# A change to a kernel

A Trainium2 kernel in raw Bass. Each change is traced through the code before it is run; then its result is given, and at the end why.

## The inputs

From the reference program:

~~~python
D_MODEL = 1024
BATCH = 1
SEQ = 512
DEPTH = 2
N_A_LAYERS = DEPTH // 2
N_B_LAYERS = DEPTH - N_A_LAYERS
Q_BLOCK = 128
NEG_INF = -1e30
NORM_EPS = 1e-6
NSA_HEADS = 16
NSA_GROUPS = 4
NSA_HPG = NSA_HEADS // NSA_GROUPS
NSA_DH = 64
CMP_BLOCK = 32
CMP_STRIDE = 16
CMP_HIDDEN = 256
SLC_BLOCK = 64
SLC_TOP = 16
WINDOW = 512
FORCE_SCORE = 1e4
NSA_IN_WIDTH = NSA_HEADS * NSA_DH + 6 * NSA_GROUPS * NSA_DH + 3 * NSA_HEADS
MLA_HEADS = 8
QK_NOPE = 128
QK_ROPE = 64
MLA_V = 128
Q_LORA = 384
KV_LORA = 256
ROPE_THETA = 10000.0
FFN_HIDDEN = -(-8 * D_MODEL // (3 * 256)) * 256
_gather_bg = jax.vmap(jax.vmap(lambda src, idx: src[idx]))
N_MIXERS = 2
N_GDN_LAYERS = (DEPTH + N_MIXERS - 1) // N_MIXERS
N_GLA_LAYERS = DEPTH // N_MIXERS
CHUNK = 64
CONV_K = 4
GDN_HEADS = 8
GDN_DK = 128
GDN_DV = 256
GDN_KEY = GDN_HEADS * GDN_DK
GDN_VAL = GDN_HEADS * GDN_DV
GDN_QKV = 2 * GDN_KEY + GDN_VAL
GDN_IN = GDN_QKV + GDN_VAL + 2 * GDN_HEADS
GLA_HEADS = 4
GLA_DK = 128
GLA_DV = 256
def setup_inputs(seed=0):
    out = dict(first_inputs(seed))
    for name, value in second_inputs(seed + 1).items():
        if name != "x":
            out[name + "_2"] = value
    return out
def setup_inputs(seed=0):
    import zlib
    import numpy as np
    out = dict(_drawn_inputs(seed))
    spreads = {}
    factors = {'a_attn_norm': 3.999,
     'a_q_norm': 8.0,
     'a_kcmp_norm': 8.0,
     'a_kslc_norm': 8.0,
     'a_kwin_norm': 8.0,
     'a_cmp_pos_k': 8.0,
     'a_cmp_pos_v': 5.612,
     'a_cmp_k_b1': 8.0,
     'a_cmp_v_b1': 8.0,
     'kv_norm': 8.0,
     'kv_c_norm': 8.0,
     'kv_k_norm': 8.0,
     'b_attn_norm': 8.0,
     'b_q_a_norm': 8.0,
     'b_q_norm': 8.0,
     'gdn_norm_w_2': 8.0,
     'gla_b_gk_2': 6.682,
     'gla_norm_w_2': 8.0}
    for name, (base, spread) in spreads.items():
        noise = np.random.default_rng([zlib.crc32(name.encode()), seed]).standard_normal(out[name].shape)
        drawn = base * np.exp(spread * noise) if base else spread * noise
        out[name] = jnp.asarray(drawn.astype(out[name].dtype))
    for name, factor in factors.items():
        out[name] = (out[name] * factor).astype(out[name].dtype)
    return out
~~~

## The kernel

This version passes the check below. Parts that the changes do not touch are left out, as marked.

~~~python
from contextlib import ExitStack
import numpy as np
import concourse.bass as bass
from concourse import mybir
P = 128
F32, F32R = mybir.dt.float32, mybir.dt.float32r
ALU = mybir.AluOpType
ACT = mybir.ActivationFunctionType
AX_X = mybir.AxisListType.X
T = 512
D = 1024
TT = T // P
DC = D // P
BIG = 3e32
HEADS, GROUPS, DH = 16, 4, 64
# ... lines 16 to 71 left out
def build_in(nc, io, ctx):
# ... lines 73 to 175 left out
    NPAIR = HEADS // 2
# ... lines 177 to 179 left out
    qT = take(NPAIR, T)
# ... lines 181 to 214 left out
    blocks = [flat2(pcT[:, :, :]).rearrange("p (c n) -> p c n", c=CMPC), flat2(qT[:, NPAIR // 2:, :]).rearrange("p (c n) -> p c n", c=CMPC)]
    bias_first = [var[:, :], bias_pair0]
    bias_later = [[plain[:, 6 + odd, :] for plain in (hT, h_raw)] for odd in range(2)]
    STEP_PIECES = [[(0, 0), (2, 0)], [(3, 0)], [(1, 0), (1, 1)], [(3, 1)], [(0, 1), (2, 1)]]
    PAIR_STEPS = len(STEP_PIECES)
    STEPS = NPAIR * PAIR_STEPS
    POOL_STEPS = 6
# ... lines 222 to 246 left out
        before = [u for u in range(w) if TURNS[u][2] == TURNS[w][2]]
# ... lines 248 to 283 left out
    def pair_step(v):
        pair, rest = divmod(v, PAIR_STEPS)
# ... lines 286 to 293 left out
    for two in range(2, STEPS, 2):
        SHARED += [(SCORE, v) for v in (two + 2, two + 3) if v < STEPS] + [(TURN, two), (TURN, two + 1)]
# ... lines 296 to 307 left out
    def ops_before(v):
        return sum(2 * len(STEP_PIECES[u % PAIR_STEPS]) for u in range(v))
# ... lines 310 to 347 left out
    def pe_nsa(pe):
# ... lines 349 to 514 left out
        def turn(v):
# ... lines 516 to 519 left out
            for ab in range(2):
                if v < POOL_STEPS:
                    pe.wait_ge(S("n_weighted_pool"), 2 * v + ab + 1)
                elif ab == 0:
                    pe.wait_ge(S("n_weighted"), v - POOL_STEPS + 1)
                else:
                    pe.wait_ge(S("n_weighted_pool"), POOL_STEPS + v + 1)
# ... lines 527 to 529 left out
        def values(v):
            pair, pieces = pair_step(v)
            bank = 6 + pair % 2
            if v % PAIR_STEPS == 0:
# ... lines 534 to 567 left out
        for v in range(2, STEPS, 2):
            if v + 2 < STEPS:
# ... lines 570 to 581 left out
        values(STEPS - 1)
# ... lines 583 to 590 left out
        for q in range(4):
# ... lines 592 to 594 left out
            if q == 0:
                pe.wait_ge(S("n_o_split"), NPAIR - 1)
                for n in range(2):
                    out(n, range(DC - 1))
                pe.wait_ge(S("n_o_split"), NPAIR)
# ... lines 600 to 608 left out
    def act_nsa(act):
# ... lines 610 to 754 left out
        def upper_o(pair):
            act.wait_ge(S("n_valued"), (pair + 1) * PAIR_STEPS)
# ... lines 757 to 764 left out
        for v in range(STEPS):
            if v == 1:
                exps(3)
            if 2 <= v < STEPS - 2:
# ... lines 769 to 774 left out
            if v % PAIR_STEPS == 1 and v > 1:
                upper_o(v // PAIR_STEPS - 1)
# ... lines 777 to 782 left out
        upper_o(NPAIR - 1)
        nsa_passed(act_panels)
    def dve_nsa(dve, link):
# ... lines 786 to 875 left out
        def head_bias(pair, ab):
            slope = float(np.float32(2.0 ** (-8.0 * (2 * pair + ab + 1) / HEADS)))
            nc.vector.tensor_scalar(bias_of(pair)[ab], alibi, slope, None, ALU.mult).then_inc(S("n_head_bias"), 1)
# ... lines 879 to 928 left out
        nc.vector.tensor_scalar(kcmp_st, ps[:, 4, PIECE:PIECE + P], kc_sum, None, ALU.mult).then_inc(S("n_kcmp_vector"), 1)
        await_turned(dve, "kcmp")
        by_group = lambda out: out[:, :, :].rearrange("p (g a) d -> p g a d", a=2)
        for half in range(2):
            last = nc.vector.tensor_scalar(by_group(kbd)[:, :, half, :], ps[:, turn_bank("kcmp"), 0:P].rearrange("p (g j) -> p g j", g=GROUPS),
                                           V("kcmp_norm"), mask_k[:, half:half + 1], ALU.mult, ALU.mult)
        last.then_inc(S("n_read_d"), 1)
        dve.wait_ge(S("n_kcmp_product"), 2)
        for half in range(2):
            last = nc.vector.tensor_scalar(by_group(vbd)[:, :, half, :], ps[:, 5, PIECE:PIECE + KV_COLS].rearrange("p (g d) -> p g d", g=GROUPS),
                                           mask_v[:, half:half + 1], None, ALU.mult)
        last.then_inc(S("n_kcmp_vector"), 1)
        cmp_bias(0)
        normed(N_Q[1])
        inverse(N_Q[1])
        stage_queries(N_Q[1], 0)
        stage_queries(N_Q[1], 1)
        cmp_weights(0)
        save_queries(N_Q[1], 0)
        save_queries(N_Q[1], 1)
        head_bias(0, 0)
        head_bias(0, 1)
        cmp_bias(1)
        normed(N_Q[2])
        inverse(N_Q[2])
        stage_queries(N_Q[2], 0)
        stage_queries(N_Q[2], 1)
        cmp_weights(1)
        save_queries(N_Q[2], 0)
        save_queries(N_Q[2], 1)
        def biased(v):
            pair, pieces = pair_step(v)
            if v % PAIR_STEPS == 0:
                dve.wait_ge(S("n_head_bias"), 2 * pair + 2)
            if v == 2:
                dve.wait_ge(S("n_reduced"), 2 * len(N_NORMED))
            if v >= NB:
                dve.wait_ge(S("n_turned"), v - NB + 1)
            wait_apart(dve, "n_scores", v + 1)
            k = 0
            for t, br, at, n in pieces:
                for ab in range(2):
                    nc.vector.tensor_tensor_reduce(out=prob[v % NB][:, ab, at:at + n], in0=ps[:, BANKS_OF[SCORE, v] + ab, at:at + n], in1=bias_of(pair)[ab][:, T - n:T],
                                                   scale=1.0, scalar=3e38, op0=ALU.add, op1=ALU.min,
                                                   accum_out=pmin[v % NB][:, k:k + 1]).then_inc(S("n_biased"), 1)
                    k += 1
        def inverse_sums(v):
            dve.wait_ge(S("n_exp"), ops_before(v + 1))
            sums = psum[v % NB][:, 0:2 * len(pair_step(v)[1])]
            nc.vector.reciprocal(sums, sums).then_inc(S("n_inv"), 1)
        def weighted(v):
            pair, pieces = pair_step(v)
            b = v % NB
            inverse_sums(v)
            dve.wait_ge(S("n_inv"), v + 1)
            for k, (t, br, at, n) in enumerate(pieces):
                gate = 2 * pair * 3 + 1 + br
                last = nc.vector.tensor_scalar(prob[b][:, 0, at:at + n], prob[b][:, 0, at:at + n], psum[b][:, 2 * k:2 * k + 1], gates[:, t, gate:gate + 1],
                                               ALU.mult, ALU.mult)
            last.then_inc(S("n_weighted"), 1)
        def lower_out(n):
            slot, i = nsa_slot(N_OUT + n // 4)
            dve.wait_ge(S("n_upper"), uppers.index(N_OUT) + n + 1)
            rows = slice(n % 4 * 4, n % 4 * 4 + 4)
            low(lo_ring[slot][:, rows, :], ring[slot][:, rows, :], hi_ring[slot][:, rows, :]).then_inc(split[slot] if n % 4 == 3 else S("out_lower"), 1)
        def lower_o(pair):
            dve.wait_ge(S("n_o_upper"), pair + 1)
            low(h_lo[:, pair, :], ps[:, 6 + pair % 2, :], h_hi[:, pair, :]).then_inc(S("n_o_split"), 1)
        biased(0)
        biased(1)
        reduce(N_Q[3], 0)
        inverse_sums(0)
        reduce(N_Q[3], 1)
        variance(N_Q[3])
        inverse_sums(1)
        inverse(N_Q[3])
        stage_queries(N_Q[3], 0)
        stage_queries(N_Q[3], 1)
        biased(2)
        cmp_bias(2)
# ... lines 1009 to 1020 stand in the diff
                cmp_weights(2)
            if v == 3:
# ... lines 1023 to 1030 stand in the diff
        def out_ready(n):
            if n % 2:
                dve.wait_ge(used[nsa_slot(N_OUT + n // 2)[0]], nsa_slot(N_OUT + n // 2)[1] + 2)
            else:
                dve.wait_ge(S("n_out"), n // 2 + 1)
        nsa_passed(dve_panels)
        dve_ffn_start(dve, link, "ffn0", "ffn_norm0", out_ready)
    uppers = [N_VC, N_KSL, N_KW, N_VSL, N_VW, N_Q0, N_Q[1], N_Q[2], N_Q[3]] + [N_OUT + q for q in range(4)]
    def pool_nsa(pool):
        def lower(p):
            slot, i = nsa_slot(p)
            wait_apart(pool, "n_upper", uppers.index(p) + 1)
            low(lo_ring[slot][:, :, :], ring[slot][:, :, :], hi_ring[slot][:, :, :], nc.gpsimd).then_inc(split[slot], 1)
        for p in (N_KW, N_VSL, N_VW, N_Q0):
            lower(p)
        for p in N_Q[2:]:
            lower(p)
        def weighted(v, ab):
            pair, pieces = pair_step(v)
            b = v % NB
            for k, (t, br, at, n) in enumerate(pieces):
                gate = (2 * pair + ab) * 3 + 1 + br
                last = nc.gpsimd.tensor_scalar(prob[b][:, ab, at:at + n], prob[b][:, ab, at:at + n], psum[b][:, 2 * k + ab:2 * k + ab + 1],
                                               gates[:, t, gate:gate + 1], ALU.mult, ALU.mult)
            last.then_inc(S("n_weighted_pool"), 1)
        for v in range(STEPS):
            pool.wait_ge(S("n_inv"), v + 1)
            if v < POOL_STEPS:
                weighted(v, 0)
            weighted(v, 1)
    fresh(AFTER_SPLIT)
    KQ, HT = DC // 2, T // 2
    BLOCK_COLS = KQ * P
    X11, X21, X22, U1, T2, T3, T4 = range(7)
    def wide(pair):
        return [flat2(part[:, :, :]) for part in pair]
    def piece(pair, n):
        return [part[:, n * KQ * HT:(n + 1) * KQ * HT].rearrange("p (k t) -> p k t", k=KQ) for part in pair]
    def tiles(plain):
        return [plain[:, n * T:(n + 1) * T] for n in range(plain.shape[1] // T)]
    upper_half, lower_half = wide((hT, h_hi)), wide((h_raw, h_lo))
    late_x = [wide(take(DC, T, parts=True)) for _ in range(2)]
    ahead6 = take(6 * KQ * HT, parts=True)
    fresh(AFTER_SPLIT)
    all14 = take(14 * KQ * HT, parts=True)
    six = take(6, T)
    ffn_silu = [take(T) for _ in range(2)]
    late_sums = take(4, BLOCK_COLS, parts=True)
    ffn_u2, ffn_y, ffn_p5, ffn_c22 = [take(HT) for _ in range(4)]
    first_hi = take(T, parts=True)[1]
    ffn_x = {"ffn0": (late_x[0][1], late_x[1][1]), "ffn1": (upper_half[1], lower_half[1])}
    ffn_x = {f: [part.rearrange("p (k t) -> p k t", k=DC) for part in parts] for f, parts in ffn_x.items()}
    ffn_act = {"ffn0": tiles(late_x[0][0]) + tiles(late_x[1][0]), "ffn1": tiles(upper_half[0]) + tiles(lower_half[0])}
    ffn_act = {f: [six[:, n, :] for n in range(6)] + later for f, later in ffn_act.items()}
    low_of = {"ffn0": {X11: (ahead6, 0), U1: (ahead6, 1), X21: (ahead6, 2), X22: (ahead6, 3), T2: (upper_half, 0), T3: (upper_half, 1), T4: (upper_half, 2)},
              "ffn1": {X11: (all14, 8), U1: (all14, 9), X21: (all14, 10), X22: (all14, 11), T2: (all14, 0), T3: (all14, 1), T4: (all14, 2)}}
    high_of = {"ffn0": {X11: (ahead6, 4), X21: (ahead6, 5), X22: (lower_half, 0), U1: (lower_half, 1), T2: (lower_half, 2), T3: (lower_half, 3), T4: (upper_half, 3)},
               "ffn1": {X11: (all14, 12), X21: (all14, 13), X22: (all14, 3), U1: (all14, 4), T2: (all14, 5), T3: (all14, 6), T4: (all14, 7)}}
    x_plain = {f: [piece(*low_of[f][x])[0] for x in range(7)] for f in low_of}
    x_low = {f: [piece(*low_of[f][x])[1] for x in range(7)] for f in low_of}
    x_high = {f: [piece(*high_of[f][x])[1] for x in range(7)] for f in high_of}
    x_by_halves = {"ffn0": (ahead6[0], 0), "ffn1": (all14[0], 8)}
    def act_parts(f, n):
        hi, lo = [flat2(part[f][(X11, X21)[n // 2]]) for part in (x_high, x_low)]
        cols = slice(n % 2 * T, (n % 2 + 1) * T)
        return hi[:, cols], lo[:, cols]
    def first_parts(f):
        return first_hi, late_sums[1][:, 0, :]
    ffn_total, ffn_square = six[:, 1, :], [six[:, 2 + n, :] for n in range(2)]
    FFN_DOWN = FC // 2
    PLAIN_PANELS = 3
    SUMS_SLOT = 1
    GU_SLOTS = {"ffn0": (3, 0, 2), "ffn1": (0, 2, 3)}
    DOWN_SLOTS = {"ffn0": (0, 2, 3, 1), "ffn1": (2, 3, 0, 1)}
    GU_BANKS = [(0, 1), (2, 3), (4, 5)]
    Y_BANK, SUM_BANK = 6, 7
    def gu_slot(f, b):
        return GU_SLOTS[f][b % 3]
    def gu_count(f, slot):
        return sum(gu_slot(f, b) == slot for b in range(FC))
# ... lines 1111 to 1997 left out
    def dve_mla(dve, link, lower):
# ... lines 1999 to 2129 left out
        def biased(v):
            pair, t, n = m_step(v)
            wait_apart(dve, "m_scores", v + 1)
            if v >= 3:
                wait_apart(dve, "m_prob_turned", v - 2)
            for ab in range(2):
                last = nc.vector.tensor_tensor_reduce(out=mprob[v % 3][:, ab, 0:n], in0=ps[:, 2 * (v % 2) + ab, 0:n], in1=causal[:, T - n:T], scale=1.0, scalar=3e38,
                                                      op0=ALU.add, op1=ALU.min, accum_out=mmin[v % 3][:, ab:ab + 1])
            link(last)
            nc.vector.tensor_tensor(mbias[v % 3], mmin[v % 3], q_inv[:, t, 2 * pair:2 * pair + 2], ALU.mult).then_inc(S("m_biased"), 1)
        def weighted(v):
            pair, t, n = m_step(v)
            dve.wait_ge(S("m_exp"), v + 1)
            link(nc.vector.reciprocal(msum[v % 3], msum[v % 3]))
            for ab in range(2):
                last = nc.vector.tensor_scalar(mprob[v % 3][:, ab, 0:n], mprob[v % 3][:, ab, 0:n], msum[v % 3][:, ab:ab + 1], None, ALU.mult)
            last.then_inc(S("m_weighted"), 1)
# ... lines 2147 to 2159 left out
        biased(0)
        save(5 * TT + 2)
        biased(1)
        query_scale(1)
        save(5 * TT + 3)
        for v in range(M_STEPS):
            weighted(v)
            if v + 2 < M_STEPS:
                biased(v + 2)
# ... lines 2169 to 3820 left out
    before = p[:, None] <= p[None, :]
# ... lines 3822 to 3921 left out
~~~

## The check

Each version is built for the chip and then run in the instruction-level simulator with its race detector on. The run must end, and the outputs must be finite and agree with the reference within bounds. A version can fail by a data race, a semaphore race, a deadlock, NaN or inf, wrong values, a read of memory that it has not written, or a refusal by the build. The simulator fills memory that was never written with NaN and refuses most reads of bytes that still belong to an earlier tile. The race detector takes semaphore waits and drains, with what follows from them, as order. Queue order serves between TensorE's matmuls and transposes, except in the row-tile case below; on another engine it does not order a compute instruction's write after an earlier compute instruction's read, whatever the distance. It also counts as data races, when nothing orders them, two engines on one PSUM bank and 32-partition quadrant, reads included; two matmuls from different row tiles of one tiling mode into one bank and quadrant; and two Pool instructions in which different Q7 cores both read or both write the same 16 partitions, the cores being counted from each operand's start partition. A wait on an engine's compute instruction covers its earlier compute instructions. Most reads of SBUF or PSUM bytes last written under another tensor's name are refused, padding included.

## Change 1, to the kernel above

~~~diff
--- before.py
+++ after.py
@@ -1009,12 +1009,17 @@
         save_queries(N_Q[3], 0)
         save_queries(N_Q[3], 1)
         for v in range(1, STEPS):
-            if v >= POOL_STEPS:
-                weighted(v)
-            if v + 2 < STEPS:
-                biased(v + 2)
-            if v + 1 < min(POOL_STEPS, STEPS):
-                inverse_sums(v + 1)
+            if v == 1:
+                biased(3)
+            elif v % 2 == 0:
+                for u in (v, v + 1):
+                    if u >= POOL_STEPS:
+                        weighted(u)
+                    else:
+                        inverse_sums(u)
+                for u in (v + 2, v + 3):
+                    if u < STEPS:
+                        biased(u)
             if v % PAIR_STEPS == 2 and v > 2:
                 lower_o(v // PAIR_STEPS - 1)
             if v == 1:
@@ -1023,8 +1028,11 @@
                 cmp_bias(3)
             if v == 4:
                 cmp_weights(3)
-            if v % PAIR_STEPS in (1, 2) and v // PAIR_STEPS + 1 < NPAIR:
-                head_bias(v // PAIR_STEPS + 1, v % PAIR_STEPS - 1)
+            if v == 1:
+                head_bias(1, 0)
+                head_bias(1, 1)
+            elif v >= PAIR_STEPS and v % PAIR_STEPS < 2 and v // PAIR_STEPS + 1 < NPAIR:
+                head_bias(v // PAIR_STEPS + 1, v % PAIR_STEPS)
             if v in OUT_PIECE_AT:
                 lower_out(OUT_PIECE_AT.index(v))
         lower_o(NPAIR - 1)
~~~

### Trace

1. The diff, hunk by hunk, all in `dve_nsa`:
   - Hunk 1 regroups `biased` (reads PSUM score banks and `bias_of`, writes `prob`, `pmin`; increments `n_biased`), `weighted` (`prob`, `psum`; `n_weighted`) and `inverse_sums` (`psum`; `n_inv`) into pairs on even v. At v=1 only `biased(3)` remains.
   - Hunk 2 moves `head_bias` (writes `bias_of(pair)`; increments `n_head_bias`). Pair 1 is made wholly at v=1, later pairs at v%5 of 0 and 1 instead of 1 and 2.
   - There are no new tensors, shapes, banks or operands.

2. Constants. NPAIR = 16//2 = 8, PAIR_STEPS = 5, STEPS = 40, POOL_STEPS = 6. NB, `bias_of` and most PE and ACT lines are left out.

3. Is each step still issued exactly once and in order?
   - Prelude: `biased(0..2)`, `inverse_sums(0)`, `inverse_sums(1)`.
   - v=1: `biased(3)`. v=2: inverses 2, 3; biased 4, 5. v=4: inverses 4, 5; biased 6, 7.
   - v=6: weighted 6, 7; biased 8, 9. v=20: weighted 20, 21; biased 22, 23.
   - v=36: weighted 36, 37; biased 38, 39. v=38: weighted 38, 39; `u < STEPS` drops 40 and 41.

   Each of 0..39 appears once, in ascending order, so `n_biased`, `n_inv` and `n_weighted` reach the old totals. Waits such as `dve.wait_ge(S("n_inv"), v + 1)` and `n_weighted >= v - POOL_STEPS + 1` keep their meaning.

4. Does a bias wait stand before its own producer? `biased` waits for `n_head_bias >= 2 * pair + 2` at v%5==0.
   - `biased(5)` is issued at v=2 and needs 4: pair 0 gave 2, and v=1 gives `head_bias(1, 0)` and `head_bias(1, 1)`. This is met; the old placement at v=2 would have come after it.
   - `biased(10)` at v=8 needs 6: pair 2 is made at v=5 and 6.
   - `biased(15)` at v=12 needs 8: v=10, 11.
   - `biased(20)` at v=18: v=15, 16. `biased(25)` at v=22: v=20, 21.
   - `biased(30)` at v=28: v=25, 26. `biased(35)` at v=32: v=30, 31.
   - At v=35, v//5+1 = 8 fails the NPAIR test.

   The count is always there in program order.

5. Does a `head_bias` write overtake an earlier DVE read of the same buffer? `bias_later` has two entries by parity, so pair p+1 would replace pair p-1's rows. Queue order does not order that write, so a wait is needed.
   - `head_bias(3, 0)` at v=10 replaces pair 1, last read by `biased(9)`. Earlier in v=10, `weighted(11)` runs `dve.wait_ge(S("n_exp"), ops_before(12))`. The exponential of step 11 takes `biased(11)`'s output, so it follows `biased(9)`.
   - v=15: pair 2 ends at step 14, and v=14 waited for step 15.
   - v=20: pair 3 ends at 19, and step 21 was waited for. v=25: pair 4 ends at 24, and v=24 waited for step 25. v=30: pair 5 ends at 29, and step 31 was waited for.
   - v=5: pair 0 ends at 4, and v=4 waited for step 5 through `inverse_sums(5)`.

   The order runs through `n_exp`; ACT's own wait on `n_biased` is among the lines left out.

6. `head_bias(1, 1)` now writes `h_raw[:, 7, :]` at v=1, if `bias_of(1)` is `bias_later[1]`. Are old readers finished? The waits no longer in front of it are those of `inverse_sums(2)` and `inverse_sums(3)`, on attention exponentials of pair 0. Those use `prob`, not this row. `biased(2)` has already waited for `n_reduced >= 2 * len(N_NORMED)`, so the projections are past. Printed lines show no reader of row 7 in between; the earlier users are left out.

7. Do the `prob` slots close a cycle? `biased(v+3)` at even v waits for `n_turned >= v + 4 - NB`.
   - With NB = 3 that is turn(v), which needs weighted(v) or pool weighting under `n_inv >= v+1`. Both are released by the pair just before in the same trip.
   - With NB = 4 it is turn(v-1), earlier still.
   - PE must first issue scores v+2 and v+3. `SHARED` lists `(SCORE, two + 2), (SCORE, two + 3)` and then `(TURN, two), (TURN, two + 1)`, so PE already works in these pairs. Should scores(v+3) or turn(v+1) need a bank freed by `biased(v+2)`, that read is issued first.

   No cycle in the printed order.

8. Can `weighted(v+1)` before `biased(v+2)` starve ACT? Step v+1 was biased in trip v-2 (step 3 in trip 1). ACT's `exps(3)` stands at v=1, and the following ones run under `2 <= v < STEPS - 2`, which fits exps(v+2) at ACT trip v, though the body is left out. The exponential of v+1 then comes before that of v+2 and needs nothing later from DVE. At v=2, `inverse_sums(3)` needs only exps(3), fed by `biased(3)`.

9. `lower_o` comes after the work of its trip.
   - v=7, pair 0: ACT's `upper_o(0)` at its trip 6 needs `n_valued >= 5`, hence turn(4), hence inverse 4, given at DVE v=4.
   - v=12, pair 1: values(9) needs weighted(9), given at v=8. `biased(15)` stands before `lower_o(1)`; it needs scores(15) and at most turn(12) at NB = 3, while values(15), the one that waits for `n_o_split` on bank 7, is later.
   - v=37, pair 6: values(34) needs weighted(34), given at v=34.

   DVE after even trips has done at least as much as before the change.

10. Where does DVE lag or cross something? After v=1 inverse 2 is missing, after v=3 inverse 4. `cmp_weights(2)` at v=1 and `cmp_bias(3)` at v=3 would hang if their PE input stood behind turn(2) and turn(4) respectively. Also `biased(7)` now precedes `cmp_weights(3)`; it would hang if its score or slot turn stood behind that product on PE. The PE positions of the compressed branch are left out, so this remains a possibility and not a finding.

11. RAW and PSUM. `weighted` keeps its `n_inv` wait between reciprocal and use, which the Trainium skill's VectorE page requires, since its drain does not make a same-engine read-after-write safe. Score reads keep `wait_apart(dve, "n_scores", v + 1)`, and bank reuse on PE counts the same ordered reads.

12. Weighing. No certain fault was met. The riskiest access is the earlier `head_bias` overwrite, closed by `n_exp` through `weighted(v + 1)` or `inverse_sums(v + 1)`; next is the crossing with the compressed branch, on unseen lines. The forecast is a pass, with deadlock as the main alternative.

Verdict before the run: it passes the check (chance of passing: 77 in 100).

### Result

The version passed the check. It also gave the right result on a Trainium2 chip.

## Why change 1 passed

A near version deadlocked:

~~~text
DeadlockException: Deadlock detected!
simulate(): machine quiescent with 57 timeline(s) still parked — deadlock:
  core 0 I-103: parked on SemWait { wait: SyncWait { sync_type: semaphore, id: 107, ant_name: Some("panel3_used"), wait_mode: sem_ge_imm, wait_value: Some(5), wait_reg: None }, receive_overhead_ns: 0 }
  core 0 I-2685: parked on SemWait { wait: SyncWait { sync_type: semaphore, id: 223, ant_name: Some("n_head_bias"), wait_mode: sem_ge_imm, wait_value: Some(4), wait_reg: None }, receive_overhead_ns: 11 }
[cut]
~~~

From that version to this one:

~~~diff
--- before.py
+++ after.py
@@ -1029,6 +1029,9 @@
             if v == 4:
                 cmp_weights(3)
-            if v % PAIR_STEPS in (1, 2) and v // PAIR_STEPS + 1 < NPAIR:
-                head_bias(v // PAIR_STEPS + 1, v % PAIR_STEPS - 1)
+            if v == 1:
+                head_bias(1, 0)
+                head_bias(1, 1)
+            elif v >= PAIR_STEPS and v % PAIR_STEPS < 2 and v // PAIR_STEPS + 1 < NPAIR:
+                head_bias(v // PAIR_STEPS + 1, v % PAIR_STEPS)
             if v in OUT_PIECE_AT:
                 lower_out(OUT_PIECE_AT.index(v))
~~~

The change could most easily have broken at the bias count. `biased(5)` opens pair 1, and by `dve.wait_ge(S("n_head_bias"), 2 * pair + 2)` it needs 4. Hunk 1 moves it from v=3 to v=2, ahead of the `head_bias` lines of that trip.

The near version still ran `head_bias(1, 1)` at the end of v=2. Pair 0 had given 2 and `head_bias(1, 0)` 1, so the count stood at 3. The vector queue then waited for an increment that it would issue only later. The message fits: I-2685 is parked on `n_head_bias` with `wait_value: Some(4)`. The `panel3_used` wait is likely only held up behind it. By the same count the old placement would also have stuck `biased(15)`, `biased(25)` and `biased(35)`, at v=12, 22 and 32 (not run).

Here `head_bias(1, 1)` runs at v=1, and later pairs are made at v%5 of 0 and 1. Pair 3 is then ready at v=11, before `biased(15)` at v=12. The rule comes from the code: an in-order queue cannot wait for its own later increment.

The earlier overwrites follow `n_exp` waits that already cover the replaced pair's last step: `weighted(11)` precedes `head_bias(3, 0)`. This holds if ACT waits for `n_biased`, which is not printed.

The trace in hindsight. Step 4 decided it: it counted 4 for `biased(5)` and saw that the old placement "would have come after it", which is the near version's deadlock.

Step 6 is false in "The waits no longer in front of it are those of `inverse_sums(2)` and `inverse_sums(3)`": `biased(4)`, with its waits on `n_scores` and, if NB is at most 4, `n_turned`, also stood before `head_bias(1, 1)` at v=2. In step 9, `biased(15)` waits for `n_turned >= 16 - NB`, which is turn(12) at NB = 3 and turn(11) at NB = 4; its argument does not change.

Steps 5 to 10 rested partly on left-out lines: `bias_of`, NB, ACT's waits, the place of the `n_o_split` wait, and the PE order of the compressed branch. The pass settles, for the simulator, step 10's possible hang and step 6's doubt about earlier users of row 7; the reported chip run gave the right result.

To carry over. When a wait and the increments it needs are issued by the same engine and a change moves the wait to an earlier trip, recount the increments issued before it for every parity of the regrouped loop.
